# A change to a kernel

A Trainium2 kernel in raw Bass. Each change is traced through the code before it is run; then its result is given, and at the end why.

## The inputs

From the reference program:

~~~python
D_MODEL = 1024
BATCH = 1
SEQ = 1024
DEPTH = 1
D_RNN = 512
N_RNN_BLOCKS = 8
RNN_BLOCK = D_RNN // N_RNN_BLOCKS
CONV_WIDTH = 4
LRU_C = 8.0
N_HEADS = 8
HEAD_DIM = 64
D_ATTN = N_HEADS * HEAD_DIM
N_IDX_HEADS = 8
IDX_DIM = 64
MAX_TOPK = 256
Q_BLOCK = 128
D_MIX = D_RNN + D_ATTN
SPLITS = (D_RNN, D_RNN, D_ATTN, HEAD_DIM, HEAD_DIM, D_ATTN, N_IDX_HEADS * IDX_DIM, IDX_DIM, N_IDX_HEADS)
D_IN = sum(SPLITS)
EPS = 1e-6
kernel_name = "hymba_rglru_dsa_adaln_block"
_drawn_inputs = setup_inputs
def setup_inputs(seed: int = 0) -> dict:
    key = jax.random.key(seed)
    ks = jax.random.split(key, 16)
    f32 = jnp.float32
    x = jax.random.normal(ks[0], (BATCH, SEQ, D_MODEL), f32)
    c = jax.random.normal(ks[1], (BATCH, D_MODEL), f32)
    norm_g = 1.0 + 0.02 * jax.random.normal(ks[2], (DEPTH, D_MODEL), f32)
    ada_w = jax.random.normal(ks[3], (DEPTH, D_MODEL, 3 * D_MODEL), f32) * (0.5 * D_MODEL ** -0.5)
    ada_b = 0.02 * jax.random.normal(ks[4], (DEPTH, 3 * D_MODEL), f32)
    w_in = jax.random.normal(ks[5], (DEPTH, D_MODEL, D_IN), f32) * (D_MODEL ** -0.5)
    conv_w = jax.random.normal(ks[6], (DEPTH, CONV_WIDTH, D_RNN), f32) * (CONV_WIDTH ** -0.5)
    conv_b = 0.02 * jax.random.normal(ks[7], (DEPTH, D_RNN), f32)
    lru_wx = jax.random.normal(ks[8], (DEPTH, N_RNN_BLOCKS, RNN_BLOCK, RNN_BLOCK), f32) * (RNN_BLOCK ** -0.5)
    lru_bx = 0.02 * jax.random.normal(ks[9], (DEPTH, D_RNN), f32)
    lru_wa = jax.random.normal(ks[10], (DEPTH, N_RNN_BLOCKS, RNN_BLOCK, RNN_BLOCK), f32) * (RNN_BLOCK ** -0.5)
    lru_ba = 0.02 * jax.random.normal(ks[11], (DEPTH, D_RNN), f32)
    a_c = jax.random.uniform(ks[12], (DEPTH, D_RNN), f32, 0.9, 0.999)
    a0 = a_c ** (1.0 / LRU_C)
    lru_a = jnp.log(a0) - jnp.log1p(-a0)
    w_out = jax.random.normal(ks[13], (DEPTH, D_MIX, D_MODEL), f32) * (D_MIX ** -0.5)
    final_g = 1.0 + 0.02 * jax.random.normal(ks[14], (D_MODEL,), f32)
    return {"x": x, "c": c, "norm_g": norm_g, "ada_w": ada_w, "ada_b": ada_b, "w_in": w_in,
            "conv_w": conv_w, "conv_b": conv_b, "lru_wx": lru_wx, "lru_bx": lru_bx,
            "lru_wa": lru_wa, "lru_ba": lru_ba, "lru_a": lru_a, "w_out": w_out, "final_g": final_g}
def setup_inputs(seed=0):
    import zlib
    import numpy as np
    out = dict(_drawn_inputs(seed))
    spreads = {}
    factors = {'norm_g': 8.0, 'conv_b': 3.405, 'lru_bx': 39.484, 'lru_ba': 41.867, 'final_g': 8.875}
    for name, (base, spread) in spreads.items():
        noise = np.random.default_rng([zlib.crc32(name.encode()), seed]).standard_normal(out[name].shape)
        drawn = base * np.exp(spread * noise) if base else spread * noise
        out[name] = __import__('jax').numpy.asarray(drawn.astype(out[name].dtype))
    for name, factor in factors.items():
        out[name] = (out[name] * factor).astype(out[name].dtype)
    return out
~~~

## The kernel

This version passes the check below. Parts that the changes do not touch are left out, as marked.

~~~python
from contextlib import ExitStack
import concourse.bass as bass
from concourse import mybir
F32 = mybir.dt.float32
F32R = mybir.dt.float32r
BF16 = mybir.dt.bfloat16
F16 = mybir.dt.float16
I32 = mybir.dt.int32
P = 128
S = 1024
D = 1024
KC = D // P
NT = S // P
HALF = 512
HD = 64
NH = 8
D_RNN = 512
CT = D_RNN // P
CONV = 4
LRU_C = 8.0
TOPK = 256
# ... lines 22 to 27 stand in the diff
TILES = [("kiwi", 0, 72)] + [("qi", p, P) for p in range(4)]
for _ct in range(CT):
    TILES += [("xr", _ct, P), ("gr", _ct, P)]
TILES += [("gate", 0, P), ("kv", 0, P)] + [("q", p, P) for p in range(4)] + [("ga", p, P) for p in range(4)]
NJ = len(TILES)
J = {(kind, n): j for j, (kind, n, _) in enumerate(TILES)}
STEPS = {j: 1 if t[0] == "gate" else KC for j, t in enumerate(TILES)}
SLAB = {}
for _j, (_kind, _n, _w) in enumerate(TILES):
    if _kind != "gate":
# ... lines 38 to 43 stand in the diff
UNITS = [(i, h) for h in range(NH) for a, b in PAIRS for i in (a, b)]
def keys_of(i):
    return (i + 1) * P
SCORE_OFF = {i: sum(keys_of(t) for t in range(2, i)) for i in range(2, NT)}
BIAS_OFF = {i: sum(keys_of(t) for t in range(i)) for i in range(NT)}
RAW_KINDS = ("kiwi", "qi", "kv", "q")
RAW_USE = [j for j, t in enumerate(TILES) if t[0] in RAW_KINDS]
EVAC = {j: n for n, j in enumerate(j for j, t in enumerate(TILES) if t[0] not in ("xr", "gr"))}
QS = [j for j in RAW_USE if TILES[j][0] in ("qi", "q")]
ATT = [1, 0, 4, 7, 6, 5, 3, 2]
LAG_T = 1
# ... lines 55 to 60 left out
WO_START = 5
OUT_START = 20
# ... lines 63 to 69 stand in the diff
OWN_US = 0.45
UPDATE_US = 0.48
UPDATE_LAG = 0.8
TABLE = {"silu": "silu", "sig": "sigmoid", "decay": "sigmoid", "root": "sqrt"}
MASK_ORDER = (3, 4, 5, 0, 1, 2)
def stages():
    work = {}
    def add(engine, event, us, rank, *after):
        work[event] = (engine, us, rank, [a if isinstance(a[0], tuple) else (a, 0.1) for a in after])
    raw_use = [j for j, t in enumerate(TILES) if t[0] in RAW_KINDS]
    stacks = [j for j, t in enumerate(TILES) if t[0] in ("qi", "q")]
    for j, (kind, n, _) in enumerate(TILES):
        w = SLAB.get(j)
# ... lines 83 to 95 stand in the diff
            need = [done] + (rnn_free[-1:] if kind in RAW_KINDS else [])
            if kind in RAW_KINDS and raw_use.index(j):
                need.append(("after", raw_use[raw_use.index(j) - 1]))
            if kind == "qi" and stacks.index(j):
                need.append(("stack", stacks[stacks.index(j) - 1]))
# ... lines 101 to 109 left out
            need = [("evac", j)]
# ... lines 111 to 118 left out
        if kind in ("kiwi", "kv"):
            add("SP", ("stack", j), 1.2, 1, ("after", j))
        if kind in ("qi", "q"):
            add("SP", ("stack", j), 2.4, 1, ("after", j))
        if kind == "xr":
            for t in range(CONV):
                need = [(("conv", n, t - 1), 0.0)] if t else [done]
# ... lines 126 to 128 left out
        if kind == "gr":
            c = n
            add("ACT", ("silu", c), 1.1, 2, done, ("yr", c - 2) if c >= 2 else ("gacc", KC - 1))
            for g in (0, 1):
                before = ("sig", c, 0) if g else ("sig", c - 1, 1) if c else ("relu", len(UNITS) - 2)
                add("PE", ("gates", c, g), 1.9, 1, (("conv", c, 3), 0.3), before)
            add("ACT", ("sig", c, 0), 1.2, 2, ("gates", c, 0), ("stack", J["qi", 3]), *([("rnn", c - 1, 3)] if c else []))
            add("ACT", ("sig", c, 1), 1.2, 2, ("gates", c, 1), *([("rnn", c - 1, 3)] if c else []))
            add("POOL", ("pool_gx", c), 2.5, 2, ("sig", c, 0))
            add("ACT", ("decay", c), 3.7, 2, (("sig", c, 1), 0.0), *([("rnn", c - 1, 4)] if c else []))
            add("ACT", ("root", c), 1.15, 2, (("decay", c), 0.0))
            for step, (us, after) in enumerate(((1.3, [("root", c)]), (1.3, [("root", c)]), (0.8, []), (1.3, [(("pool_gx", c), 0.3)]), (2.4, []))):
# ... lines 141 to 161 stand in the diff
        add("ACT", ("relu", u), 0.2 + n / 1200, 1, ("idx", u), *([("sum", u - 2)] if u >= 2 else []))
        add("DVE", ("sum", u), 0.2 + n / (950 if h else 1800), 1, ("relu", u), *([(("sum", u - 1), 0.0)] if u else []))
    last = len(UNITS) - 1
    for k in range(KC):
        add("SP", ("adag", k), 0.7, 3, (("kstep", 0, k), 0.5))
# ... lines 167 to 177 left out
    for it in range(SEARCH_BITS):
# ... lines 179 to 181 left out
        for c in range(3):
            need = (("count", it, c - 1) if c else ("own", it - 1)) if c or it else ("prep",)
# ... lines 184 to 186 left out
    add("DVE", ("own_thr",), 0.3, 4, ("own", SEARCH_BITS - 1))
    before = []
    for c in MASK_ORDER:
        n = keys_of(PICK[c])
        add("ACT", ("cmp", c), 0.5 + n / 1200, 5, ("post",) if c < ACT_COLS else ("own_thr",), *[("cmp", b) for b in before])
# ... lines 192 to 198 stand in the diff
    table = [""]
    todo = list(work)
    while todo:
        ready = []
        for event in todo:
            engine, us, rank, after = work[event]
# ... lines 205 to 209 left out
        for r in sorted(ready):
            engine = work[r[3]][0]
# ... lines 212 to 215 left out
        start, _, _, event = min(first.values())
        engine, us = work[event][:2]
# ... lines 218 to 229 left out
    return order
ORDER = stages()
# ... lines 232 to 240 stand in the diff
    for g in range(LAST_STEP + 1):
        if g >= LAG_Y and (g - LAG_Y) % 8 == 0 and (g - LAG_Y) // 8 < NT:
# ... lines 243 to 253 left out
PT_BY_USE = {u: key for key, u in PT_USE.items()}
def layer_kernel(nc, x, small, ada_w, ada_b, w_tiles, lru_wx, lru_wa, w_out, final_g, out):
# ... lines 256 to 258 left out
    with ExitStack() as ctx:
        def sem(name):
            return ctx.enter_context(nc.semaphore(name))
        base = (nc.sbuf_base + 63) // 64 * 64
        end = nc.sbuf_usable_end
        free = [base]
# ... lines 265 to 269 left out
        def sb(name, at, shape, dt=F32):
            t = nc.alloc_sbuf_tensor_at(name, shape, dt, offset=at)
            return t
        R_H = region(65536)
        ada = [[sb(f"ada{k}_{n}", R_H + 32768 * (k // 4) + 16384 * n + 4096 * (k % 4), [P, 2, D // 2]) for n in range(2)] for k in range(KC)]
        h_hi = sb("h_hi", R_H, [P, KC, S], F32R)
        h_lo = sb("h_lo", R_H + 32768, [P, KC, S], F32R)
        wo_hi = sb("wo_hi", R_H, [P, KC, D], F32R)
# ... lines 278 to 286 stand in the diff
        pt_lo = sb("pt_lo", R_W + 16384, [P, NT, 2, P], F32R)
# ... lines 288 to 293 stand in the diff
        R_V = region(4096)
        lru_w = sb("lru_w", R_V, [P, 2, CT, P])
        v_pair = sb("v_pair", R_V, [P, NT, P], F32R)
        R_S = region(4 * sum(keys_of(i) for i in range(2, NT)))
# ... lines 298 to 307 left out
        R_R = region(12288)
        raw = sb("raw", R_R, [P, S])
# ... lines 310 to 323 left out
        R_YR = region(16384)
        R_GA = region(16384)
        xt = sb("xt", R_YR, [P, KC, S])
# ... lines 327 to 331 left out
        rnn = {}
# ... lines 333 to 341 left out
        ident = sb("ident", region(512), [P, P])
# ... lines 343 to 361 left out
        w_idx = tiny(NT * NH)
# ... lines 363 to 371 left out
        rsum = tiny(NH * 2)
        rinv = tiny(2)
# ... lines 374 to 386 stand in the diff
        pad_ok = sem("pad_ok")
        sq_ok = sem("sq_ok")
# ... lines 389 to 392 left out
        xn_ok = sem("xn_ok")
        xt_ps = sem("xt_ps")
        xt_act = sem("xt_act")
        tanh_c = sem("tanh_c")
        c_ok = sem("c_ok")
        mod_ps = sem("mod_ps")
# ... lines 399 to 404 stand in the diff
        cst_ok = sem("cst_ok")
        w_split = sem("w_split")
        proj_done = sem("proj_done")
        evac_done = sem("evac_done")
        wi_ps = sem("wi_ps")
        wi_ok = sem("wi_ok")
# ... lines 411 to 417 left out
        slot_done = sem("slot_done")
        slot_free = sem("slot_free")
        summed = sem("summed")
        masked = sem("masked")
        conv_ok = sem("conv_ok")
        act_rnn = sem("act_rnn")
        silu_ok = sem("silu_ok")
        gx_ok = sem("gx_ok")
# ... lines 426 to 476 left out
        def bank(b, w=HALF):
            return psum[b][:, 0:w]
        def prob_of(g):
# ... lines 480 to 510 stand in the diff
                    sp.wait_ge(halves_ok, RAW_USE.index(o[1]) + 1)
                    if kind in ("kiwi", "kv"):
                        s = keyi_dup if kind == "kiwi" else key_dup
                        sp.dma_start(f32(key_hi[64:128, :]), f32(key_hi[0:64, :])).then_inc(s, 16)
                        sp.dma_start(f32(key_lo[64:128, :]), f32(key_lo[0:64, :])).then_inc(s, 16)
                    else:
                        even, odd = 2 * n, 2 * n + 1
                        for dst, src in ((qs[0:64, even, :], half_hi[0:64, :]), (qs[64:128, even, :], half_lo[0:64, :]),
                                         (qs[64:128, odd, :], half_hi[64:128, :]), (qs[0:64, odd, :], half_lo[64:128, :])):
# ... lines 520 to 526 stand in the diff
                    sp.dma_start(gate_b[:, :], ada_b[2 * D:3 * D].rearrange("(a d) -> a d", a=1)
                                 .partition_broadcast(P)).then_inc(gateb_in, 16)
            sp.wait_ge(proj_done, NJ)
            for m in range(KC):
                sp.dma_start(wo_raw[:, m, :], w_out[m * P:(m + 1) * P, :]).then_inc(wo_in[m], 16)
            sp.wait_ge(bias_ok, len(PICK))
            sp.wait_ge(halves_ok, len(RAW_USE))
            sp.wait_ge(evac_done, len(EVAC))
            for ti in range(2):
                sp.dma_start(x_res[ti][:, :], x[ATT[ti] * P:(ATT[ti] + 1) * P, :]).then_inc(xres_in[ti], 16)
            sp.wait_ge(att_ps, 16)
            sp.dma_start(fg_bc, final_g.rearrange("(a c q) -> a c q", a=1, q=P).partition_broadcast(P)).then_inc(fg_in, 16)
            for ti, i in enumerate(ATT):
                if ti == NT - 1:
                    for half in range(2):
                        t = slice(half * HALF, (half + 1) * HALF)
                        sp.wait_ge(last_ok, half + 1)
                        sp.dma_start(out[i * P:(i + 1) * P, t], x_res[ti % 2][:, t]).then_inc(out_dma, 16)
                    break
                sp.wait_ge(fin_ok, ti + 1)
                sp.dma_start(out[i * P:(i + 1) * P, :], x_res[ti % 2][:, :]).then_inc(out_dma, 16)
                if ti + 2 < NT:
                    nxt = ATT[ti + 2]
                    sp.wait_ge(out_dma, 16 * (ti + 1))
                    sp.dma_start(x_res[ti % 2][:, :], x[nxt * P:(nxt + 1) * P, :]).then_inc(xres_in[ti % 2], 16)
            sp.wait_ge(out_dma, 16 * (NT + 1))
        @block.gpsimd
        def _(pool):
# ... lines 555 to 566 left out
            for t in range(NT):
                pool.wait_ge(sq_ok, t + 1)
# ... lines 569 to 579 stand in the diff
            def causal(i):
# ... lines 581 to 588 stand in the diff
                pool.wait_ge(evac_done, EVAC[j] + 1)
                if kind in ("kiwi", "kv"):
                    if kind == "kv":
                        pool.wait_ge(slot_done, IDX_SLOTS)
                    nc.gpsimd.tensor_tensor(key_lo[0:64, :], raw[0:64, :], f32(key_hi[0:64, :]), ALU.subtract).then_inc(halves_ok, 1)
                if kind in ("qi", "q"):
# ... lines 595 to 598 left out
                    if kind == "q":
                        link(nc.gpsimd.tensor_scalar(half_hi[:, :], raw[:, :], 1.0, 0.0, ALU.mult, ALU.add))
                    nc.gpsimd.tensor_tensor(half_lo[:, 0:HALF], raw[:, 0:HALF], f32(half_hi[:, 0:HALF]), ALU.subtract)
                    nc.gpsimd.tensor_tensor(half_lo[:, HALF:], raw[:, HALF:], f32(half_hi[:, HALF:]), ALU.subtract).then_inc(halves_ok, 1)
                if kind == "gate":
# ... lines 604 to 610 stand in the diff
                if o[0] == "causal":
                    pool.wait_ge(summed, len(UNITS))
# ... lines 613 to 621 left out
                if o[0] == "pool_gx":
                    gx = rnn["gx"][:, :]
                    pool.wait_ge(slot_free, SLOT["gates", o[1], 0] + 1)
                    nc.gpsimd.tensor_tensor(gx, gx, rnn["xc"][:, :], ALU.mult).then_inc(gx_ok, 1)
                if o[0] == "yr":
                    ct = o[1]
                    pool.wait_ge(rnn_dve, 5 * ct + 5)
                    pool.wait_ge(silu_ok, ct + 1)
                    nc.gpsimd.tensor_tensor(yr[:, ct, :], yr[:, ct, :], rnn[f"gr{ct % 2}"][:, :], ALU.mult).then_inc(rnn_done, 1)
                if o[0] == "vlo":
                    pool.wait_ge(v_evac, 1)
                    nc.gpsimd.tensor_tensor(v_pair[:, :, HD:P], v_raw[:, :, :], f32(v_pair[:, :, 0:HD]), ALU.subtract).then_inc(v_ok, 1)
            for m in range(KC):
                pool.wait_ge(wo_hi_ok, m + 1)
                nc.gpsimd.tensor_tensor(wo_lo[:, m, :], wo_raw[:, m, :], f32(wo_hi[:, m, :]), ALU.subtract).then_inc(wo_ok, 1)
            def split_yr(ti):
# ... lines 638 to 640 left out
                nc.gpsimd.tensor_tensor(yr_lo[:, :, t], yr[:, :, t], f32(yr_hi[ti % 2][:, :, :]), ALU.subtract).then_inc(yr_ok, 1)
# ... lines 642 to 662 left out
        def _(act):
            act.wait_ge(small_in, 16)
# ... lines 665 to 690 stand in the diff
                        act.wait_ge(halves_ok, r)
                    if kind == "qi" and n == 0:
# ... lines 693 to 699 left out
                if kind == "kv":
                    act.wait_ge(slot_done, IDX_SLOTS)
                if kind == "qi":
                    act.wait_ge(stacked, 64 * QS.index(j))
# ... lines 704 to 716 left out
                ins.then_inc(evac_done, 1)
            def search(it, c):
# ... lines 719 to 724 left out
                nc.scalar.activation(junk[i], score_sb[:, SCORE_OFF[i]:SCORE_OFF[i] + keys_of(i)], ACT.Sign,
                                     bias=cand[:, c:c + 1], scale=-1.0, accum_out=cnt[:, c:c + 1]).then_inc(count_a, 1)
            relus = 0
            for o in ORDER["ACT"]:
                if o[0] == "evac":
# ... lines 730 to 736 stand in the diff
                    n = keys_of(i)
                    act.wait_ge(slot_done, slot + 1)
                    if relus >= 2:
                        act.wait_ge(summed, relus - 1)
                    nc.scalar.activation(relu_sb[relus % 2][:, 0:n], pairs[PAIR["idx", o[1]]][:, 0:n], ACT.Relu, scale=HD ** -0.5).then_inc(slot_free, 1)
                    relus += 1
                if o[0] == "sig":
                    ct, g = o[1:]
                    if ct == 0:
                        act.wait_ge(stacked, 16 * 16)
                    else:
                        act.wait_ge(rnn_dve, 5 * ct - 1)
                    act.wait_ge(slot_done, SLOT["gates", ct, g] + 1)
                    dst = rnn["gx"] if g == 0 else rnn["a"]
                    nc.scalar.activation(dst[:, :], pairs[2][:, :], ACT.Sigmoid,
                                         bias=sm[:, 52 + 4 * g + ct:53 + 4 * g + ct]).then_inc(slot_free, 1)
                if o[0] == "silu":
                    act.wait_ge(proj_done, J["gr", o[1]] + 1)
                    if o[1] >= 2:
# ... lines 756 to 762 stand in the diff
                    act.wait_ge(rnn_dve, 5 * ct)
                    nc.scalar.activation(rnn["th"][:, :], rnn["a"][:, :], ACT.Tanh, scale=cst[:, 12 + ct:13 + ct]).then_inc(act_rnn, 1)
                    act.wait_ge(act_rnn, 3 * ct + 1)
                    nc.scalar.activation(rnn["a"][:, :], rnn["a"][:, :], ACT.Exp, scale=cst[:, 8 + ct:9 + ct]).then_inc(act_rnn, 1)
                if o[0] == "root":
                    nc.scalar.activation(rnn["s"][:, :], rnn["th"][:, :], ACT.Sqrt).then_inc(act_rnn, 1)
                if o[0] == "sign":
                    act.wait_ge(sign_ok, 1)
                    for c in range(ACT_COLS):
                        i = PICK[c]
                        sc = score_sb[:, SCORE_OFF[i]:SCORE_OFF[i] + keys_of(i)]
                        nc.scalar.activation(sc, sc, ACT.Copy, scale=sign[:, c:c + 1]).then_inc(signed, 1)
                if o[0] == "count_a":
                    search(o[1], o[2])
                if o[0] == "vcopy":
                    act.wait_ge(v_ps, 1)
                    nc.scalar.activation(v_raw[:, :, :], psum[4][:, :].rearrange("p (c d) -> p c d", d=HD), ACT.Copy)
                    nc.scalar.activation(v_pair[:, :, 0:HD], psum[4][:, :].rearrange("p (c d) -> p c d", d=HD), ACT.Copy).then_inc(v_evac, 1)
                if o[0] == "cmp":
# ... lines 782 to 789 left out
                    nc.scalar.activation(t, score_sb[:, SCORE_OFF[i]:SCORE_OFF[i] + n], ACT.Sign, bias=neg_thr[:, c:c + 1],
                                         scale=sign[:, c:c + 1], accum_out=cnt[:, c:c + 1]).then_inc(compared, 1)
# ... lines 792 to 797 left out
            for g in range(LAST_STEP + 1):
# ... lines 799 to 812 left out
                if LAG_T <= g < 64 + LAG_T:
                    i = ATT[(g - LAG_T) // 8]
                    pair, hh = divmod(g - LAG_T, 2)
# ... lines 816 to 823 left out
                if g < 64:
# ... lines 825 to 829 left out
                    nc.scalar.activation(prob_of(g)[:, 0:n], prob_of(g)[:, 0:n], ACT.Exp, bias=negmax[:, g % 3:g % 3 + 1],
                                         scale=-1.0, accum_out=rsum[:, g % 16:g % 16 + 1]).then_inc(exp_ok, 1)
# ... lines 832 to 853 left out
                if WO_START <= g < WO_START + KC:
                    m = g - WO_START
                    act.wait_ge(wo_in[m], 16)
                    nc.scalar.activation(wo_hi[:, m, :], wo_raw[:, m, :], ACT.Copy).then_inc(wo_hi_ok, 1)
        @block.vector
        def _(dve):
# ... lines 860 to 881 left out
            link(nc.vector.scalar_tensor_tensor(s1, e, 2.0, s1, ALU.mult, ALU.add))
            nc.vector.tensor_scalar(cst[:, 8:12], s1, -LRU_C, None, ALU.mult)
# ... lines 884 to 890 stand in the diff
                g0, g1 = MOD_GROUPS[n]
                v_acc = acc[:, :].rearrange("p (b m) -> p b m", b=2)[:, :, g0 * P:g1 * P]
                dve.wait_ge(ada_in[k][n], 16)
                if k == 0:
                    dve.wait_ge(c_ok, 1)
                    nc.vector.tensor_scalar(v_acc, ada[k][n][:, :, :], c_act[:, k:k + 1], None, ALU.mult).then_inc(acc_ok[n], 1)
                else:
                    dve.wait_ge(acc_ok[n], k)
                    nc.vector.scalar_tensor_tensor(v_acc, ada[k][n][:, :, :], c_act[:, k:k + 1], v_acc, ALU.mult, ALU.add).then_inc(acc_ok[n], 1)
            def modulation(n):
                g0, g1 = MOD_GROUPS[n]
                dve.wait_ge(mod_ps, n + 1)
                v_mod, v_ps, v_b = (t.rearrange("p (b k) -> p b k", b=2)[:, :, g0:g1] for t in (mod[:, :], psum[7 - n][:, 0:16], sm[:, 16:32]))
                link(nc.vector.tensor_tensor(v_mod, v_ps, v_b, ALU.add))
                nc.vector.scalar_tensor_tensor(mod[:, 8 + g0:8 + g1], mod[:, 8 + g0:8 + g1], 1.0, sm[:, 8 + g0:8 + g1], ALU.add, ALU.mult).then_inc(mod_ok, 1)
# ... lines 906 to 921 stand in the diff
            def cols(c, t):
# ... lines 923 to 983 left out
            def mask(c):
# ... lines 985 to 987 left out
                dve.wait_ge(compared, MASK_ORDER.index(c) + 1)
# ... lines 989 to 993 left out
            dve.wait_ge(wi_ok, 1)
            sums = 0
# ... lines 996 to 1006 stand in the diff
                        dve.wait_ge(conv_ok, CONV * ct + t)
                        nc.vector.scalar_tensor_tensor(xc[:, t:], src[:, 0:S - t], sm[:, 35 - t + 4 * ct:36 - t + 4 * ct], xc[:, t:],
                                                       ALU.mult, ALU.add).then_inc(conv_ok, 1)
                if o[0] == "gacc":
# ... lines 1011 to 1040 left out
                if o[0] == "sum":
# ... lines 1042 to 1046 left out
                    src = relu_sb[sums % 2][:, 0:n]
# ... lines 1048 to 1053 left out
                if o[0] == "rnn":
                    ct, step = o[1:]
# ... lines 1056 to 1072 left out
            for g in range(LAST_STEP + 1):
                if g < 64:
# ... lines 1075 to 1081 left out
                    nc.vector.tensor_tensor_reduce(out=prob_of(g)[:, 0:n], in0=pairs[2 + g % 2][:, 0:n], in1=bias_sb[:, BIAS_OFF[i]:BIAS_OFF[i] + n],
                                                   scale=HD ** -0.5, scalar=BIG, op0=ALU.add, op1=ALU.min,
# ... lines 1084 to 1117 left out
                if LAG_T <= g < 64 + LAG_T:
                    i = ATT[(g - LAG_T) // 8]
                    hh = (g - LAG_T) % 2
                    for b in range((keys_of(i) + HALF - 1) // HALF):
# ... lines 1122 to 1124 left out
                        nc.vector.tensor_tensor(pt_lo[:, 4 * b:4 * b + nc4, hh, :], psum[use % 2][:, 0:nc4 * P].rearrange("p (c q) -> p c q", q=P),
                                                f32(pt_hi[:, 4 * b:4 * b + nc4, hh, :]), ALU.subtract).then_inc(t_lo, 1)
# ... lines 1127 to 1143 left out
            for half in range(2):
                t = slice(half * HALF, (half + 1) * HALF)
                xs = x_res[(NT - 1) % 2][:, t].rearrange("p (c q) -> p c q", q=P)
                nc.vector.scalar_tensor_tensor(xs, xs, ssq[:, 3:4], fg_bc[:, 4 * half:4 * half + 4, :], ALU.mult, ALU.mult).then_inc(last_ok, 1)
# ... lines 1148 to 1213 stand in the diff
                    pe.wait_ge(slot_free, len(SLOT))
                    for t in range(NT):
                        ins = nc.tensor.transpose(psum[4][:, t * HD:(t + 1) * HD], raw[64:128, t * P:(t + 1) * P], ident[64:128, 64:128])
                    ins.then_inc(v_ps, 1)
                if o[0] == "idx":
                    i, h = UNITS[o[1]]
                    slot = SLOT[o]
                    if slot == 0:
                        pe.wait_ge(wi_ok, 1)
                        pe.wait_ge(keyi_dup, 32)
                    if o[1] % HEAD_UNITS == 0:
# ... lines 1225 to 1230 stand in the diff
                        dst = psum[2 * PAIR[o] + c // HALF][:, 0:w]
                        nc.tensor.matmul(dst, qs[:, h, i * P:(i + 1) * P], key_hi[:, c:c + w], start=True, stop=False)
                        ins = nc.tensor.matmul(dst, qs[:, h, i * P:(i + 1) * P], key_lo[:, c:c + w], start=False, stop=True)
                    ins.then_inc(slot_done, 1)
                if o[0] == "gates":
                    ct, g = o[1:]
                    pe.wait_ge(conv_ok, CONV * (ct + 1))
# ... lines 1238 to 1240 left out
                        ins = nc.tensor.matmul(bank(2 * PAIR[o] + c), lru_w[:, g, ct, :], rnn["xc"][:, c * HALF:(c + 1) * HALF], start=True, stop=True)
                    ins.then_inc(slot_done, 1)
            def wait_pt_free(use):
                what, n, _ = PT_BY_USE[use - 2]
# ... lines 1245 to 1330 left out
def kernel(**inputs):
# ... lines 1332 to 1340 left out
    conv = a["conv_w"][0].reshape(CONV, CT, P).transpose(2, 1, 0).reshape(P, CT * CONV)
# ... lines 1342 to 1355 left out
~~~

## The check

Each version is built for the chip and then run in the instruction-level simulator with its race detector on. The run must end, and the outputs must be finite and agree with the reference within bounds. A version can fail by a data race, a semaphore race, a deadlock, NaN or inf, wrong values, a read of memory that it has not written, or a refusal by the build. The simulator fills memory that was never written with NaN and refuses most reads of bytes that still belong to an earlier tile.

## Change 1, to the kernel above

~~~diff
--- before.py
+++ after.py
@@ -22,6 +22,8 @@
 EPS = 1e-6
 BIG = 3.0e38
 MOD_GROUPS = [(0, KC // 2), (KC // 2, KC)]
+LO_POOL = (2, 3)
+LO_DVE = [k for k in range(KC) if k not in LO_POOL]
 SEARCH_BITS = 31
 COL = dict(xr=0, gr=512, q=1024, kv=1536, ga=1664, qi=2176, kiwi=2688)
 D_IN = 2760
@@ -38,6 +40,11 @@
         SLAB[_j] = len(SLAB)
 SLAB_TILE = {w: j for j, w in SLAB.items()}
 NW = len(SLAB)
+SLAB_BUF = {w: w if w < 4 else (w - 1) % 3 for w in range(NW)}
+SLAB_PREV = {w: max([v for v in range(w) if SLAB_BUF[v] == SLAB_BUF[w]], default=None) for w in range(NW)}
+FIRST = 3
+PROJ_PAIR = {j: j if j < FIRST else (j + 1) % 2 for j in range(NJ)}
+PROJ_PREV = {j: max([i for i in range(j) if PROJ_PAIR[i] == PROJ_PAIR[j]], default=None) for j in range(NJ)}
 PICK = [7, 6, 5, 4, 3, 2]
 ACT_COLS = 3
 PAIRS = ((7, 2), (6, 3), (5, 4))
@@ -63,7 +70,8 @@
 PIECES = {g: [2 * (g - OUT_START), 2 * (g - OUT_START) + 1] for g in range(OUT_START, 2 * OUT_START - LAG_OUT)}
 PIECES.update({g: [g - LAG_OUT] for g in range(2 * OUT_START - LAG_OUT, LAST_STEP)})
 HEAD_UNITS = 2 * len(PICK)
-FIRST_US = 37.0
+FIRST_US = dict(PE=30.0, ACT=55.0, DVE=56.0, POOL=42.0, SP=40.0)
+FIRST_STEP_US = (3.46, 0.1, 0.6)
 SPLIT_US = 3.9
 COUNT_A_US = (1.38, 1.27, 1.16)
 COUNT_US = (0.98, 0.84, 0.71)
@@ -83,13 +91,14 @@
         for k in range(STEPS[j]):
             need = []
             if k == 0:
-                need.append(("split", w) if w is not None else ("gacc", KC - 1))
-                if j >= 2:
-                    before = TILES[j - 2][:2]
-                    need.append({"xr": ("conv", before[1], 3), "gr": ("silu", before[1])}.get(before[0], ("evac", j - 2)))
+                if w is None or w > FIRST:
+                    need.append(("split", w) if w is not None else ("gacc", KC - 1))
+                if PROJ_PREV[j] is not None:
+                    before = TILES[PROJ_PREV[j]][:2]
+                    need.append({"xr": ("conv", before[1], 3), "gr": ("silu", before[1])}.get(before[0], ("evac", PROJ_PREV[j])))
             if j or k:
                 need.append((("kstep", j, k - 1) if k else ("kstep", j - 1, STEPS[j - 1] - 1), 0.0))
-            add("PE", ("kstep", j, k), 1.8 if kind == "gate" else 1.37, 10, *need)
+            add("PE", ("kstep", j, k), 1.8 if kind == "gate" else FIRST_STEP_US[j] if j < FIRST else 1.37, 10, *need)
         done = (("kstep", j, STEPS[j] - 1), 0.2)
         rnn_free = [("rnn", c, 4) for c in range(CT) if J["gr", c] < j]
         if kind not in ("xr", "gr"):
@@ -141,21 +150,22 @@
                 add("DVE", ("rnn", c, step), us, 3, *after, *([(("rnn", c, step - 1), 0.1)] if step else []))
             add("POOL", ("yr", c), 2.5, 2, ("rnn", c, 4), ("silu", c))
     for w in range(NW):
-        need = [("split", w - 2)] if w >= 2 else []
-        if w >= 3:
+        if w <= FIRST:
+            continue
+        need = [("kstep", SLAB_TILE[SLAB_PREV[w]], KC - 1)]
+        if w > FIRST + 1:
             need.append((("load", w - 1), 0.0))
         add("SP", ("load", w), 0.7, 2, *need)
-        need = [(("load", w), 5.0)]
-        if w >= 2:
-            need.append(("kstep", SLAB_TILE[w - 2], KC - 1))
-        add("POOL", ("split", w), SPLIT_US, 5, *need)
-    add("PE", ("wi",), 0.9, 1, ("evac", 0), ("kstep", 1, KC - 1))
+        add("POOL", ("split", w), SPLIT_US, 5, (("load", w), 5.0))
+    add("PE", ("wi",), 0.9, 1, ("evac", 0), ("kstep", FIRST - 1, KC - 1))
     add("ACT", ("wi_out",), 0.3, 1, ("wi",))
     for u, (i, h) in enumerate(UNITS):
         n = keys_of(i)
         need = [(("stack", J["qi", h // 2]), 2.8), (("stack", J["kiwi", 0]), 2.8), ("wi_out",)]
         if u >= 2:
             need.append(("relu", u - 2))
+        if u == 1:
+            need.append(("evac", FIRST - 1))
         if u:
             need.append((("idx", u - 1), 0.0))
         add("PE", ("idx", u), 2 * n / 2400 + 0.06, 2, *need)
@@ -192,7 +202,7 @@
         if c >= ACT_COLS:
             add("DVE", ("mask", c), 1.0 + n / 280, 7, ("cmp", c), *[("mask", b) for b in before])
         before = [c]
-    free = dict(PE=FIRST_US, ACT=FIRST_US, DVE=FIRST_US, POOL=0.0, SP=0.0)
+    free = dict(FIRST_US)
     end = {}
     order = {engine: [] for engine in free}
     slots = []
@@ -232,9 +242,10 @@
 SLOT, PAIR, BEFORE = {}, {}, {}
 for _o in ORDER["PE"]:
     if _o[0] in ("idx", "gates"):
-        _pair = 2 + _o[1] % 2 if _o[0] == "idx" else 2
+        _pair = 3 - _o[1] % 2 if _o[0] == "idx" else 2
         BEFORE[_o] = max([SLOT[b] for b in SLOT if PAIR[b] == _pair], default=None)
         SLOT[_o], PAIR[_o] = len(SLOT), _pair
+XT_BANK = [u % 4 if u < KC else 2 + u % 4 for u in range(2 * KC)]
 IDX_SLOTS = max(SLOT["idx", u] for u in range(len(UNITS))) + 1
 def pt_ring():
     uses = {}
@@ -278,9 +289,9 @@
         wo_raw = sb("wo_raw", R_H + 32768, [P, KC, D])
         wo_lo = sb("wo_lo", R_H + 32768, [P, KC, D], F32R)
         R_W = region(24576)
-        w_raw = [sb(f"w_raw{b}", R_W + 4096 * b, [P, KC, P]) for b in range(2)]
-        w_hi = [sb(f"w_hi{b}", R_W + 8192 + 4096 * b, [P, KC, P], F32R) for b in range(2)]
-        w_lo = [sb(f"w_lo{b}", R_W + 16384 + 4096 * b, [P, KC, P], F32R) for b in range(2)]
+        w_raw = [sb(f"w_raw{b}", R_W + 4096 * b, [P, KC, P]) for b in range(3)]
+        w_lo = [sb(f"w_lo{b}", R_W + 4096 * b, [P, KC, P], F32R) for b in range(3)]
+        w_hi = [sb(f"w_hi{b}", R_W + 12288 + 4096 * b, [P, KC, P], F32R) for b in range(3)]
         prob = [sb(f"prob{b}", R_W + 4096 * b, [P, S]) for b in range(2)]
         prob_early = sb("prob_early", R_W + 2048, [P, keys_of(1)])
         pt_hi = sb("pt_hi", R_W + 8192, [P, NT, 2, P], F32R)
@@ -288,6 +299,9 @@
         R_Q = region(32768)
         x_sb = sb("x_sb", R_Q, [P, NT, D])
         qs = sb("qs", R_Q, [P, NH, S], F32R)
+        w_raw.append(sb("w_raw3", R_Q + 6 * 4096, [P, KC, P]))
+        w_lo.append(sb("w_lo3", R_Q + 6 * 4096, [P, KC, P], F32R))
+        w_hi.append(sb("w_hi3", R_Q + 7 * 4096, [P, KC, P], F32R))
         R_K = region(8192)
         key_hi = sb("key_hi", R_K, [P, S], F32R)
         key_lo = sb("key_lo", R_K + 4096, [P, S], F32R)
@@ -374,13 +388,13 @@
         ssq = tiny(4)
         pairs = [ctx.enter_context(nc.psum_tensor(f"pair{b}", [P, 2 * HALF], F32)) for b in range(4)]
         psum = [pairs[b // 2][:, (b % 2) * HALF:(b % 2 + 1) * HALF] for b in range(8)]
-        proj_ps = ((0, 1), (2, 3))
+        proj_ps = ((0, 1), (2, 3), (4, 5))
         own_miss = psum[7][:, 0:len(PICK) - ACT_COLS].bitcast(I32)
         low, carry = (psum[7][:, ACT_COLS * n:ACT_COLS * (n + 1)].bitcast(I32) for n in (2, 3))
         small_in = sem("small_in")
         x_in = [sem(f"x_in{t}") for t in range(NT)]
         ada_in = [[sem(f"ada_in{k}_{n}") for n in range(2)] for k in range(KC)]
-        w_in_s = [sem(f"w_in{b}") for b in range(2)]
+        w_in_s = [sem(f"w_in{b}") for b in range(4)]
         lru_in = sem("lru_in")
         ident_ok = sem("ident_ok")
         consts_ok = sem("consts_ok")
@@ -399,6 +413,7 @@
         acc_ok = [sem(f"acc_ok{n}") for n in range(2)]
         mod_ok = sem("mod_ok")
         h_full = sem("h_full")
+        h_lo_pool = sem("h_lo_pool")
         h_hi_ok = sem("h_hi_ok")
         h_lo_ok = sem("h_lo_ok")
         exp_a = sem("exp_a")
@@ -480,31 +495,51 @@
             return (prob[0], prob[1], prob_late if g >= 16 else prob_early)[g % 3]
         def f32(ap):
             return ap.bitcast(F32)
+        def wait_low(engine, k):
+            if k in LO_POOL:
+                engine.wait_ge(h_lo_pool, LO_POOL.index(k) + 1)
+            else:
+                engine.wait_ge(h_lo_ok, LO_DVE.index(k) + 1)
+        def slab_use(w):
+            return sum(SLAB_BUF[v] == SLAB_BUF[w] for v in range(w + 1))
         block = ctx.enter_context(nc.Block())
         @block.sync
         def _(sp):
             def load_slab(w):
                 kind, n, width = TILES[SLAB_TILE[w]]
                 c0 = COL[kind] + n * P
-                if w >= 2:
-                    sp.wait_ge(w_split, w - 1)
+                if w == FIRST:
+                    sp.wait_ge(xt_ps, 2 * KC)
+                if SLAB_PREV[w] is not None:
+                    sp.wait_ge(proj_done, SLAB_TILE[SLAB_PREV[w]] + 1)
                 src = w_tiles[:, KC * c0:KC * (c0 + width)].rearrange("p (k c) -> p k c", k=KC)
-                sp.dma_start(w_raw[w % 2][:, :, 0:width], src).then_inc(w_in_s[w % 2], 16)
+                sp.dma_start(w_raw[SLAB_BUF[w]][:, :, 0:width], src).then_inc(w_in_s[SLAB_BUF[w]], 16)
             sp.dma_start(sm[:, :], small).then_inc(small_in, 16)
-            for t in range(NT):
+            def load_x(t):
                 sp.dma_start(x_sb[:, t, :], x[t * P:(t + 1) * P, :]).then_inc(x_in[t], 16)
-            for n in range(2):
-                load_slab(n)
-                for k in range(KC):
-                    src = ada_w[k * P:(k + 1) * P, 0:2 * D].rearrange("p (b m) -> p b m", b=2)
-                    sp.dma_start(ada[k][n][:, :, :], src[:, :, n * (D // 2):(n + 1) * (D // 2)]).then_inc(ada_in[k][n], 16)
+            def load_ada(k, n):
+                src = ada_w[k * P:(k + 1) * P, 0:2 * D].rearrange("p (b m) -> p b m", b=2)
+                sp.dma_start(ada[k][n][:, :, :], src[:, :, n * (D // 2):(n + 1) * (D // 2)]).then_inc(ada_in[k][n], 16)
+            for t in range(NT // 2):
+                load_x(t)
+            for k in range(KC):
+                load_ada(k, 0)
+                if k < NT // 2:
+                    load_x(NT // 2 + k)
+                if k == NT // 2:
+                    load_slab(0)
+            load_slab(1)
+            load_slab(2)
+            for k in range(KC):
+                load_ada(k, 1)
+            load_slab(FIRST)
             sp.wait_ge(pad_ok, 1)
             for g, src in ((0, lru_wx), (1, lru_wa)):
                 v = src.rearrange("(t e) c d -> e c t d", e=2)
                 for e in range(2):
                     sp.dma_start(lru_w[64 * e:64 * e + 64, g, :, 64 * e:64 * e + 64], v[e]).then_inc(lru_in, 16)
             for o in ORDER["SP"]:
-                if o[0] == "load" and o[1] >= 2:
+                if o[0] == "load":
                     load_slab(o[1])
                 if o[0] == "stack":
                     kind, n, _ = TILES[o[1]]
@@ -520,7 +555,7 @@
                             sp.dma_start(f32(dst), f32(src)).then_inc(stacked, 16)
                 if o[0] == "adag":
                     k = o[1]
-                    sp.wait_ge(h_lo_ok, k + 1)
+                    wait_low(sp, k)
                     sp.dma_start(ada_g[:, k, :], ada_w[k * P:(k + 1) * P, 2 * D:3 * D]).then_inc(adag_in[k], 16)
                 if o[0] == "gateb":
                     sp.wait_ge(rnn_dve, 5 * CT)
@@ -569,11 +604,11 @@
                 link(nc.gpsimd.tensor_scalar(ss[:, t:t + 1], ss[:, t:t + 1], 1.0 / D, EPS, ALU.mult, ALU.add))
                 nc.gpsimd.tensor_tensor(rstd[:, t:t + 1], ss[:, t:t + 1], n_half[:, :], ALU.pow).then_inc(rstd_ok, 1)
             def split_slab(w):
-                pool.wait_ge(w_in_s[w % 2], 16 * (w // 2 + 1))
+                pool.wait_ge(w_in_s[SLAB_BUF[w]], 16 * slab_use(w))
                 width = TILES[SLAB_TILE[w]][2]
-                if w >= 2:
-                    pool.wait_ge(proj_done, SLAB_TILE[w - 2] + 1)
-                src, hi, lo = (t[w % 2][:, :, 0:width] for t in (w_raw, w_hi, w_lo))
+                if SLAB_PREV[w] is not None:
+                    pool.wait_ge(proj_done, SLAB_TILE[SLAB_PREV[w]] + 1)
+                src, hi, lo = (t[SLAB_BUF[w]][:, :, 0:width] for t in (w_raw, w_hi, w_lo))
                 link(nc.gpsimd.tensor_scalar(hi, src, 1.0, 0.0, ALU.mult, ALU.add))
                 nc.gpsimd.tensor_tensor(lo[:, 0:4, :], src[:, 0:4, :], f32(hi)[:, 0:4, :], ALU.subtract)
                 nc.gpsimd.tensor_tensor(lo[:, 4:8, :], src[:, 4:8, :], f32(hi)[:, 4:8, :], ALU.subtract).then_inc(w_split, 1)
@@ -581,8 +616,12 @@
                 d = score_sb[:, SCORE_OFF[i] + i * P:SCORE_OFF[i] + keys_of(i)]
                 nc.gpsimd.affine_select(out=d, in_=d, compare_op=ALU.is_ge, fill=-BIG, base=0,
                                         pattern=[[-1, P]], channel_multiplier=1).then_inc(masked, 1)
-            split_slab(0)
-            split_slab(1)
+            for w in range(FIRST):
+                split_slab(w)
+            for k in LO_POOL:
+                pool.wait_ge(h_full, k + 1)
+                nc.gpsimd.tensor_tensor(h_lo[:, k, :], xt[:, k, :], f32(h_hi[:, k, :]), ALU.subtract).then_inc(h_lo_pool, 1)
+            split_slab(FIRST)
             stacks = [0]
             def after_evac(j):
                 kind, n, _ = TILES[j]
@@ -604,7 +643,7 @@
                     pool.wait_ge(gateb_in, 16)
                     nc.gpsimd.tensor_tensor(gate_bc[:, :], gate_bc[:, :], gate_b[:, :], ALU.add).then_inc(gate_ok, 1)
             for o in ORDER["POOL"]:
-                if o[0] == "split" and o[1] >= 2:
+                if o[0] == "split" and o[1] > FIRST:
                     split_slab(o[1])
                 if o[0] == "after":
                     after_evac(o[1])
@@ -665,26 +704,38 @@
             nc.scalar.activation(c_act[:, :], sm[:, 0:8], ACT.Tanh, scale=0.5).then_inc(tanh_c, 1)
             act.wait_ge(cst_ok, 1)
             nc.scalar.activation(poly[:, 0:4], cst[:, 16:20], ACT.Exp, scale=-1.0).then_inc(exp_a, 1)
-            for t in range(NT):
+            def square(t):
                 act.wait_ge(x_in[t], 16)
                 if t >= 2:
                     act.wait_ge(sq_ok, t - 1)
                 nc.scalar.activation((raw, gate_b)[t % 2][:, :], x_sb[:, t, :], ACT.Square, accum_out=ss[:, t:t + 1]).then_inc(sq_ok, 1)
-            for u in range(2 * KC):
+            def copy_xt(u):
                 half, k = divmod(u, KC)
                 act.wait_ge(xt_ps, u + 1)
-                nc.scalar.activation(xt[:, k, half * HALF:(half + 1) * HALF], bank(u % 4), ACT.Copy).then_inc(xt_act, 1)
-            for k in range(KC):
+                nc.scalar.activation(xt[:, k, half * HALF:(half + 1) * HALF], bank(XT_BANK[u]), ACT.Copy).then_inc(xt_act, 1)
+            def modulate(k):
                 act.wait_ge(mod_ok, k // (KC // 2) + 1)
-                act.wait_ge(xt_act, 2 * KC)
+                act.wait_ge(xt_act, KC + k + 1)
                 shift, scale = mod[:, k:k + 1], mod[:, 8 + k:9 + k]
                 nc.scalar.activation(h_hi[:, k, :], xt[:, k, :], ACT.Identity, bias=shift, scale=scale).then_inc(h_hi_ok, 1)
                 act.wait_ge(h_hi_ok, k + 1)
                 nc.scalar.activation(xt[:, k, :], xt[:, k, :], ACT.Identity, bias=shift, scale=scale).then_inc(h_full, 1)
+            for t in range(NT):
+                square(t)
+                if t >= NT // 2:
+                    copy_xt(2 * (t - NT // 2))
+                    copy_xt(2 * (t - NT // 2) + 1)
+            for u in range(KC, KC + 6):
+                copy_xt(u)
+            modulate(0)
+            copy_xt(KC + 6)
+            copy_xt(KC + 7)
+            for k in range(1, KC):
+                modulate(k)
             def evacuate(j):
                 kind, n, width = TILES[j]
                 act.wait_ge(proj_done, j + 1)
-                src = pairs[j % 2]
+                src = pairs[PROJ_PAIR[j]]
                 if kind in RAW_KINDS:
                     r = RAW_USE.index(j)
                     if r:
@@ -730,7 +781,7 @@
                     evacuate(o[1])
                 if o[0] == "wi_out":
                     act.wait_ge(wi_ps, 1)
-                    nc.scalar.activation(w_idx[:, :], psum[4][:, 0:NT * NH], ACT.Copy, scale=NH ** -0.5).then_inc(wi_ok, 1)
+                    nc.scalar.activation(w_idx[:, :], psum[6][:, 0:NT * NH], ACT.Copy, scale=NH ** -0.5).then_inc(wi_ok, 1)
                 if o[0] == "relu":
                     i, h = UNITS[o[1]]
                     slot = SLOT["idx", o[1]]
@@ -756,7 +807,7 @@
                         act.wait_ge(rnn_done, o[1] - 1)
                     else:
                         act.wait_ge(gacc_ok, KC)
-                    nc.scalar.activation(rnn[f"gr{o[1] % 2}"][:, :], pairs[J["gr", o[1]] % 2][:, :], ACT.Silu).then_inc(silu_ok, 1)
+                    nc.scalar.activation(rnn[f"gr{o[1] % 2}"][:, :], pairs[PROJ_PAIR[J["gr", o[1]]]][:, :], ACT.Silu).then_inc(silu_ok, 1)
                 if o[0] == "decay":
                     ct = o[1]
                     act.wait_ge(slot_free, SLOT["gates", ct, 1] + 1)
@@ -884,7 +935,7 @@
             nc.vector.tensor_scalar(cst[:, 12:16], s1, LRU_C / 2, None, ALU.mult).then_inc(cst_ok, 1)
             dve.wait_ge(ident_ok, 1)
             nc.vector.tensor_tensor(fold[:, :], ident[:, 0:HD], ident[:, HD:P], ALU.add).then_inc(consts_ok, 1)
-            for t in range(NT):
+            def normalize(t):
                 dve.wait_ge(rstd_ok, t + 1)
                 nc.vector.tensor_scalar(x_sb[:, t, :], x_sb[:, t, :], rstd[:, t:t + 1], None, ALU.mult).then_inc(xn_ok, 1)
             def accumulate(k, n):
@@ -906,16 +957,21 @@
             def low_half(k):
                 dve.wait_ge(h_full, k + 1)
                 nc.vector.tensor_tensor(h_lo[:, k, :], xt[:, k, :], f32(h_hi[:, k, :]), ALU.subtract).then_inc(h_lo_ok, 1)
+            for t in range(NT // 2):
+                normalize(t)
             for k in range(KC):
                 accumulate(k, 0)
+                if k < NT // 2:
+                    normalize(NT // 2 + k)
+            modulation(0)
             accumulate(0, 1)
             accumulate(1, 1)
-            modulation(0)
+            low_half(0)
             accumulate(2, 1)
             accumulate(3, 1)
-            for k in range(KC // 2):
-                low_half(k)
-                accumulate(KC // 2 + k, 1)
+            low_half(1)
+            for k in range(KC // 2, KC):
+                accumulate(k, 1)
             modulation(1)
             for k in range(KC // 2, KC):
                 low_half(k)
@@ -996,11 +1052,12 @@
             for o in ORDER["DVE"]:
                 if o[0] == "conv":
                     ct, t = o[1:]
-                    xc, src = rnn["xc"], pairs[J["xr", ct] % 2]
+                    xc, src = rnn["xc"], pairs[PROJ_PAIR[J["xr", ct]]]
                     if t == 0:
                         dve.wait_ge(proj_done, J["xr", ct] + 1)
                         if ct:
                             dve.wait_ge(gx_ok, ct)
+                            dve.wait_ge(slot_done, SLOT["gates", ct - 1, 1] + 1)
                         nc.vector.tensor_scalar(xc[:, :], src[:, :], sm[:, 35 + 4 * ct:36 + 4 * ct], sm[:, 48 + ct:49 + ct],
                                                 ALU.mult, ALU.add).then_inc(conv_ok, 1)
                     else:
@@ -1148,66 +1205,96 @@
         @block.tensor
         def _(pe):
             pe.wait_ge(ident_ok, 1)
-            for half in range(2):
-                for k in range(KC):
-                    u = half * KC + k
-                    if k == 0:
-                        pe.wait_ge(xn_ok, 4 * (half + 1))
-                    if u >= 4:
-                        pe.wait_ge(xt_act, u - 3)
-                    for t in range(4):
-                        ins = nc.tensor.transpose(psum[u % 4][:, t * P:(t + 1) * P], x_sb[:, 4 * half + t, k * P:(k + 1) * P], ident[:, :])
-                    ins.then_inc(xt_ps, 1)
+            def transpose_x(u):
+                half, k = divmod(u, KC)
+                pe.wait_ge(xn_ok, 4 * (half + 1))
+                if half:
+                    pe.wait_ge(xt_act, max(KC, u - 3))
+                elif u >= 4:
+                    pe.wait_ge(xt_act, u - 3)
+                for t in range(4):
+                    ins = nc.tensor.transpose(psum[XT_BANK[u]][:, t * P:(t + 1) * P], x_sb[:, 4 * half + t, k * P:(k + 1) * P], ident[:, :])
+                ins.then_inc(xt_ps, 1)
             def mod_sums(g):
                 g0, g1 = MOD_GROUPS[g]
                 pe.wait_ge(acc_ok[g], KC)
                 for n in [*range(g0, g1), *range(KC + g0, KC + g1)]:
                     ins = nc.tensor.matmul(psum[7 - g][:, n:n + 1], acc[:, n * P:(n + 1) * P], ones[:, :], start=True, stop=True)
                 ins.then_inc(mod_ps, 1)
+            def first_part(j, k, low):
+                width = TILES[j][2]
+                if k == 0 and not low:
+                    pe.wait_ge(w_split, SLAB[j] + 1)
+                    pe.wait_ge(xt_act, (KC, KC + 6, KC + 8)[j])
+                pe.wait_ge(h_hi_ok, k + 1)
+                if low:
+                    wait_low(pe, k)
+                w_high, w_low = w_hi[SLAB_BUF[SLAB[j]]], w_lo[SLAB_BUF[SLAB[j]]]
+                for p, (w, hh) in enumerate([(w_high, h_lo)] if low else [(w_high, h_hi), (w_low, h_hi)]):
+                    for half in range(2):
+                        ins = nc.tensor.matmul(psum[proj_ps[PROJ_PAIR[j]][half]][0:width, :], w[:, k, 0:width], hh[:, k, half * HALF:(half + 1) * HALF],
+                                               start=(k == 0 and p == 0 and low == 0), stop=(k == KC - 1 and low == 1))
+                if k == KC - 1 and low:
+                    ins.then_inc(proj_done, 1)
             def kstep(j, k):
                 kind, n, width = TILES[j]
-                banks = proj_ps[j % 2]
+                banks = proj_ps[PROJ_PAIR[j]]
                 if k == 0:
                     if kind != "gate":
                         pe.wait_ge(w_split, SLAB[j] + 1)
                     else:
                         pe.wait_ge(gacc_ok, KC)
-                    if j >= 2:
-                        before, ct, _ = TILES[j - 2]
-                        if before == "xr":
-                            pe.wait_ge(conv_ok, CONV * (ct + 1))
-                        elif before == "gr":
-                            pe.wait_ge(silu_ok, ct + 1)
-                        else:
-                            pe.wait_ge(evac_done, EVAC[j - 2] + 1)
-                if j == 0:
-                    pe.wait_ge(h_hi_ok, k + 1)
-                    pe.wait_ge(h_lo_ok, k + 1)
+                    before, ct, _ = TILES[PROJ_PREV[j]]
+                    if before == "xr":
+                        pe.wait_ge(conv_ok, CONV * (ct + 1))
+                    elif before == "gr":
+                        pe.wait_ge(silu_ok, ct + 1)
+                    else:
+                        pe.wait_ge(evac_done, EVAC[PROJ_PREV[j]] + 1)
                 if kind == "gate":
                     for half in range(2):
                         ins = nc.tensor.matmul(bank(banks[half]), ones[:, :].to_broadcast([P, P]), gate_acc[:, half * HALF:(half + 1) * HALF],
                                                start=True, stop=True)
                 else:
-                    b = SLAB[j] % 2
+                    b = SLAB_BUF[SLAB[j]]
                     for p, (w, hh) in enumerate(((w_hi, h_hi), (w_hi, h_lo), (w_lo, h_hi))):
                         for half in range(2):
                             ins = nc.tensor.matmul(psum[banks[half]][0:width, :], w[b][:, k, 0:width], hh[:, k, half * HALF:(half + 1) * HALF],
                                                    start=(k == 0 and p == 0), stop=(k == KC - 1 and p == 2))
                 if k == STEPS[j] - 1:
                     ins.then_inc(proj_done, 1)
+            def first_two(k):
+                for low in range(2):
+                    for j in range(2):
+                        first_part(j, k, low)
+            def third(k):
+                for low in range(2):
+                    first_part(2, k, low)
+            for u in range(KC + 6):
+                transpose_x(u)
             mod_sums(0)
-            for k in range(KC):
-                if k == KC // 2 - 1:
-                    mod_sums(1)
-                for j in range(2):
-                    kstep(j, k)
+            for u in range(KC + 6, 2 * KC):
+                transpose_x(u)
+            first_two(0)
+            first_two(1)
+            third(0)
+            first_two(2)
+            third(1)
+            first_two(3)
+            third(2)
+            mod_sums(1)
+            third(3)
+            for k in range(KC // 2, KC):
+                first_two(k)
+            for k in range(KC // 2, KC):
+                third(k)
             for o in ORDER["PE"]:
-                if o[0] == "kstep" and o[1] >= 2:
+                if o[0] == "kstep" and o[1] >= FIRST:
                     kstep(o[1], o[2])
                 if o[0] == "wi":
                     pe.wait_ge(evac_done, 1)
                     for t in range(NT):
-                        ins = nc.tensor.transpose(psum[4][:, t * NH:(t + 1) * NH], raw[64:72, t * P:(t + 1) * P], ident[64:72, 64:72])
+                        ins = nc.tensor.transpose(psum[6][:, t * NH:(t + 1) * NH], raw[64:72, t * P:(t + 1) * P], ident[64:72, 64:72])
                     ins.then_inc(wi_ps, 1)
                 if o[0] == "vtr":
                     pe.wait_ge(evac_done, EVAC[J["kv", 0]] + 1)
@@ -1225,6 +1312,8 @@
                         pe.wait_ge(stacked, 64 * (h // 2 + 1))
                     if BEFORE[o] is not None:
                         pe.wait_ge(slot_free, BEFORE[o] + 1)
+                    elif PAIR[o] == PROJ_PAIR[FIRST - 1]:
+                        pe.wait_ge(evac_done, FIRST)
                     n = keys_of(i)
                     for c in range(0, n, HALF):
                         w = min(HALF, n - c)
~~~

### Trace

1. The diff, hunk by hunk.
   - New constants: `LO_POOL`, `LO_DVE`, `SLAB_BUF`/`SLAB_PREV`, `FIRST`, `PROJ_PAIR`/`PROJ_PREV`.
   - The model in `stages()`: start times, first-step costs, slab and projection dependencies.
   - `idx` takes PSUM pair `3 - u % 2`; `XT_BANK` is new.
   - `w_lo` shares bytes with `w_raw`, three buffers in R_W and a fourth in R_Q. `proj_ps` gains (4, 5), `w_in_s` has four members, `h_lo_pool` is new.
   - SP reorders loads; Pool splits three slabs, makes `h_lo` 2 and 3, then splits slab 3.
   - ACT interleaves `square`, `copy_xt`, `modulate`; `wi_out` reads `psum[6]`.
   - DVE interleaves `normalize`, `accumulate`, `low_half`; `conv` gains a `slot_done` wait.
   - PE gets `transpose_x`, `first_part` and a prologue for tiles 0 to 2; `idx` gains an `evac_done` wait.

2. Slab rotation. `SLAB_BUF` gives 0,1,2,3 for w=0..3, then w=4→0, 5→1, 6→2, 7→0. Buffer 3 serves only w=3. `SLAB_PREV[4]=0`, `[5]=1`, `[7]=4`. For w=4, SP waits `proj_done >= 1`, and Pool waits `w_in_s[0] >= 32` because `slab_use(4)` is 2. The second DMA on that semaphore is issued only after tile 0's matmuls, which follow Pool's wait for 16. No two loads share a semaphore in flight.

3. Does the in-place low half destroy its source early? `hi` is written first through `link`, then `lo[:, 0:4, :]` is written from the same elements of `src` minus `hi`, address for address. The second instruction covers 4:8 and does not touch the first's bytes. Overwriting `w_lo` by the next load needs the PE readers done, and `proj_done` of `SLAB_PREV` says so. R_W is 3×4096 + 3×4096 = 24576 bytes, exactly the region.

4. The fourth slab. `w_raw3` covers x tile 6 and later head 6 of `qs`; `w_hi3` covers x tile 7 and head 7. SP waits `xt_ps >= 16`, so every transpose of `x_sb` is done, and those follow `normalize` and `square` through `xn_ok`. Heads 6 and 7 are stacked from tile 4, whose evacuation needs `proj_done >= 5`. The PE's tile 3 matmuls precede that in program order, and the Trainium skill's TensorE page says matmuls start and complete in program order. This overlap is ordered at both ends.

5. Transpose banks. u=0..7 use 0,1,2,3,0,1,2,3; u=8..15 use 2,3,4,5,2,3,4,5. u=4 waits `xt_act` 1. u=8 enters bank 2 last used by u=6, needing 7, and waits for 8. u=9 needs 8 and waits 8. u=12 needs u=8 copied, 9, and waits 9; u=15 waits 12, enough for u=11. Every reuse is guarded.

6. First tiles against those banks. Tile 0 (banks 0,1) waits `xt_act` 8. Tile 1 (2,3) waits 14, and its last transposes are u=12 and 13. Tile 2 (4,5) waits 16. The sums use banks 7 and 6, apart from all of these. `start` is true only for k=0, p=0, low=0, once per bank; `stop` is at k=7, low=1. Increments come as tile 0, tile 1, then tile 2, matching `proj_done` 1, 2, 3.

7. Could the prologue deadlock? ACT's `square(4)` precedes copies 0 and 1, which need PE, which needs `xn_ok` 4, served by squares 0 to 3. `square(5)` follows and lets DVE pass `normalize(5)`. ACT then copies 8 to 13; PE issues u=13 after `xt_act` 10 and then `mod_sums(0)`. DVE has run `accumulate(7, 0)` and reaches `modulation(0)`; `mod_ok` 1 frees `modulate(0)`. PE issues u=14 and 15, ACT copies them. The chain moves.

8. The second half. `first_two(0)` needs `h_lo_ok` 1, after only two second-group accumulates. `first_two(1)` needs 2. `first_two(2)` and `(3)` need `h_lo_pool` 1 and 2, and Pool has only slabs 0 to 2 before them. `mod_sums(1)` needs `acc_ok[1]` 8, reached without PE. `modulate(4)` waits `mod_ok` 2, produced after it. PE's k=4 part waits `h_lo_ok` 3, since `LO_DVE` is [0,1,4,5,6,7]. `third(7)` ends the prologue.

9. The `ada` overlap. `h_hi` 0..3 lies on `ada[0..3][0]`, `h_hi` 4..7 on `ada[0..3][1]`, `h_lo` 0..3 on `ada[4..7][0]`, `h_lo` 4..7 on `ada[4..7][1]`. Does Pool's `h_lo[2]` overwrite `ada[6][0]` before DVE reads it? It waits `h_full` 3, which follows `mod_ok` 1, which follows all eight first-group accumulates. The second halves follow `mod_ok` 2. `modulate(k)` waits `xt_act` 8+k+1, which includes u=k and u=8+k.

10. `xt` reuse: the gate weights wait through `wait_low(sp, k)`, so the Pool readers for k=2,3 and the DVE readers for others are both covered.

11. Index pairs. u=0 takes pair 3 and waits `wi_ok`, so `psum[6]` has been read. That bank's earlier DVE reader, `modulation(1)`, precedes the `h_lo_ok` 3 wait on PE. u=1 takes pair 2 with `BEFORE` None and waits `evac_done` 3, which is tile 2. Later trips wait on `slot_free`.

12. Gates share pair 2 with odd u, whose last is 47, while the model still has gates after `("relu", 46)`. Could gates be ordered before idx 47? idx 47 is ready after relu 45, normally earlier. If the tie went the other way, `BEFORE` is computed from the real order, so idx 47 would wait for the gate's slot. A cycle would need relu 47 ahead of that sigmoid on ACT; the lines that use `slots` in the scheduler are left out. Nothing printed shows the bad order.

13. The new wait in `conv` for ct≥1 asks for `gates(ct-1,1)`. In the model that depends on the previous convolution and sigmoid only, both earlier, and has rank 1 on PE, so it adds protection for `xc` without a visible cycle.

14. Parity of later tiles flips: j=3 is pair 0, j=22 pair 1. `evacuate`, `conv` and `silu` all use `PROJ_PAIR`, and `kstep` waits on `PROJ_PREV`. The attention phase's opening PE waits are left out, so whether one was tied to the old last pair cannot be settled here.

15. Legality: Pool's new work touches only SBUF. `w_lo` is written as F32R before matmuls read it.

16. Forecast: no printed line fails. The riskiest new access is slab 3 on the bytes of `x_sb`, closed by `sp.wait_ge(xt_ps, 2 * KC)`. The residual doubt is the slot order near idx 47 and the attention entry. A pass is expected.

Verdict before the run: it passes the check (chance of passing: 77 in 100).

### Result

The version passed the check. It also gave the right result on a Trainium2 chip.

## Why change 1 passed

A near version failed with a data race:

~~~text
RaceCondition: Single-core race (core 0)
WRITE(rnn_xc_136) without proper synchronization with prior op READ(rnn_xc_136) which is PE instruction #647, but this WRITE is only synchronized with PE instructions through #634.
Prior Instruction I-4546 :  PE Matmult wait:S[slot_free]>=49 out=[dt.float32@pair2_set:[[1024, 128], [1, 512]]] in=[dt.float32@rnn_xc_136_set:[[1024, 128], [1, 512]], dt.float32@lru_w_91_set+512:[[1024, 128], [1, 128]]] start_tensor_calc=True stop_tensor_calc=True tile_size=(128, 128) tile_position=(0, 0) 
[cut]
~~~

From that version to this one:

~~~diff
--- before.py
+++ after.py
@@ -1058,4 +1058,5 @@
                         if ct:
                             dve.wait_ge(gx_ok, ct)
+                            dve.wait_ge(slot_done, SLOT["gates", ct - 1, 1] + 1)
                         nc.vector.tensor_scalar(xc[:, :], src[:, :], sm[:, 35 + 4 * ct:36 + 4 * ct], sm[:, 48 + ct:49 + ct],
                                                 ALU.mult, ALU.add).then_inc(conv_ok, 1)
~~~

The easiest place to break is `xc`, one buffer shared by all four convolution blocks. `conv` with `t == 0` overwrites it for block `ct`, while both gate products of block `ct - 1` read `rnn["xc"]` on the PE. `gx_ok` covers only the g = 0 product: Pool's `pool_gx` waits for `SLOT["gates", o[1], 0] + 1`. `proj_done` covers the g = 1 product only if that product precedes the projection's last matmul in PE order.

The near version lacked `dve.wait_ge(slot_done, SLOT["gates", ct - 1, 1] + 1)`. Its message names PE instruction #647, reading `rnn_xc_136` with `lru_w_91` at +512. In `[P, 2, CT, P]` an offset of 512 is g = 1, ct = 0, so the write is likely `conv` (1, 0). That write was ordered only through #634. The added wait is met only when the g = 1 product's last matmul has completed, which closes the pair.

The deciding rule comes from the code and the message: a write needs a wait that covers every earlier reader on another engine. The kernel before the change lacked this line too; likely its `ORDER["PE"]` put that product before the projection's end (not run here).

The trace in hindsight. The forecast was right. Step 13 touched the deciding line but only said that it "adds protection for `xc`"; it never showed that `gx_ok` leaves the g = 1 reader open, and step 16 put the greatest risk on slab 3. Step 8 is false in "reached without PE": before the second-group accumulates finish, DVE passes `modulation(0)`, which waits `mod_ps` 1 from `mod_sums(0)`, and `low_half(1)`, whose `h_full` needs `copy_xt(KC + 7)` and so `xt_ps` 16. That PE work is all issued before `mod_sums(1)`, so no cycle follows. Steps 12 and 14 rested on left-out lines, the slot order near idx 47 and the attention entry; the pass settles both for this build.

To carry over. When a change reorders the PE work of a kernel that reuses one SBUF buffer, list every reader of the old contents and find for each the wait that covers it before the next write; a wait on the earlier gate's consumer does not cover the later gate's matmul.
